# A change to a kernel

A Trainium2 kernel in Tile. Each change is traced through the code before it is run; then its result is given, and at the end why.

## The inputs

From the reference program:

~~~python
D_MODEL = 1024
BATCH = 1
SEQ = 256
DEPTH = 2
CTX_LEN = 256
GRID_W = 64
EPS = 1e-6
MLSTM_HEADS = 4
MLSTM_HEAD_DIM = D_MODEL // 8
MLSTM_WIDTH = MLSTM_HEADS * MLSTM_HEAD_DIM
MLSTM_CHUNK = 128
FORGET_BIAS = 4.0
SGU_GROUPS = 4
SGU_WIDTH = D_MODEL // 4
SGU_CHUNK = 128
CONV_WIDTH = D_MODEL // 4
CONV_K = 31
MIX_WIDTH = MLSTM_WIDTH + SGU_WIDTH + CONV_WIDTH
FFN_HIDDEN = int(math.ceil(8 * D_MODEL / 3 / 256)) * 256
Q_OFF = 0
K_OFF = MLSTM_WIDTH
V_OFF = 2 * MLSTM_WIDTH
O_OFF = 3 * MLSTM_WIDTH
GATE_OFF = 4 * MLSTM_WIDTH
SGU_OFF = GATE_OFF + 4 * MLSTM_HEADS
CONV_OFF = SGU_OFF + 2 * SGU_WIDTH
IN_COLS = CONV_OFF + 2 * CONV_WIDTH
HEAD_DIM = 64
N_HEADS = D_MODEL // HEAD_DIM
HEADS_A = N_HEADS // 2
HEADS_B = N_HEADS - HEADS_A
GQA_GROUP = 4
KV_A = HEADS_A // GQA_GROUP
KV_B = HEADS_B // GQA_GROUP
WINDOW = 128
Q_BLOCK = 128
HEADS_C = D_MODEL // (2 * HEAD_DIM)
FFN_HIDDEN_2 = ((8 * D_MODEL // 3 + 255) // 256) * 256
ROPE_THETA = 10000.0
NEG_INF = -1e30
def setup_inputs(seed=0):
    out = dict(first_inputs(seed))
    for name, value in second_inputs(seed + 1).items():
        if name != "x":
            out[name + "_2"] = value
    return out
def setup_inputs(seed=0):
    import zlib
    import numpy as np
    out = dict(_drawn_inputs(seed))
    spreads = {}
    factors = {'norm1_g': 5.265,
     'mlstm_g': 8.0,
     'sgu_ln_g': 8.0,
     'sgu_ln_b': 8.0,
     'sgu_b': 8.0,
     'conv_b': 8.0,
     'conv_ln_g': 8.0,
     'conv_ln_b': 8.0,
     'norm2_g': 6.511,
     'final_g': 2.76,
     'norm_mix_w_2': 8.0,
     'norm_ffn_w_2': 6.717,
     'ev_qn_a_2': 8.0,
     'ev_kn_a_2': 8.0,
     'ev_qn_b_2': 8.0,
     'ev_kn_b_2': 8.0,
     'ev_sink_a_2': 8.0,
     'od_qn_2': 8.0,
     'od_kn_2': 8.0,
     'od_lq1_2': 64.0,
     'od_lk1_2': 64.0,
     'od_lq2_2': 4.819,
     'od_lk2_2': 53.261,
     'od_subln_2': 64.0}
    for name, (base, spread) in spreads.items():
        noise = np.random.default_rng([zlib.crc32(name.encode()), seed]).standard_normal(out[name].shape)
        drawn = base * np.exp(spread * noise) if base else spread * noise
        out[name] = __import__('jax').numpy.asarray(drawn.astype(out[name].dtype))
    for name, factor in factors.items():
        out[name] = (out[name] * factor).astype(out[name].dtype)
    return out
~~~

## The kernel

This version passes the check below. Parts that the changes do not touch are left out, as marked.

~~~python
import math
from contextlib import ExitStack
import numpy as np
import concourse.bass as bass
import concourse.tile as tile
from concourse import mybir
F32 = mybir.dt.float32
F32R = mybir.dt.float32r
I32 = mybir.dt.int32
AF = mybir.ActivationFunctionType
ALU = mybir.AluOpType
AX = mybir.AxisListType
PSUM = bass.MemoryType.PSUM
D = 1024
KT = 8
T = 512
EPS = 1e-6
HID = 2816
HT = 22
HALF = 11
NEG = -1e30
CTX = (0, 256)
LAT = (256, 512)
ALL = (0, 512)
PV = {}
_off = 0
for _n, _w in (("bq", 4), ("bk", 4), ("bo", 4), ("bu", 2), ("ba", 2), ("bg", 2), ("bi", 1), ("bf", 1),
               ("mg", 4), ("cw", 62), ("cb", 2), ("clg", 2), ("clb", 2)):
    PV[_n] = (_off, _w)
    _off += _w
NPV = _off
RV = {"bv": (0, 512), "bs": (512, 256), "slg": (768, 256), "slb": (1024, 256)}
NRV = 1280
# ... lines 34 to 36 left out
CS = {"ident": (0, 128), "mf": (128, 128), "mb": (256, 128)}
NCS = 384
CG = {"sel": (0, 512), "reset": (512, 512)}
NCG = 1024
GN = {(0, 0, 1): 0, (0, 1, 1): 1, (0, 0, 2): 2, (0, 1, 2): 3, "final": 4,
# ... lines 42 to 44 left out
LOW = -300
SMM = 0
TAIL = 2
HEAD = 2
PTACT = True
MANUAL = False
LATE = 4
RATE = {"ev": 0.6, "evo": 1.5, "od": 1.8}
PE_C = [1, 3, 4]
PACE = {"m1": 1.5, "o": 1.0, "f00": 4.5, "d00": 3.0, "f01": 1.0, "d01": 1.0, "f10": 1.0, "d10": 1.0}
EV = ["k", "v", "qa0", "qa1", "qb0", "qb1"]
OD = ["k0", "q0", "k1", "q1", "k2", "q2", "k3", "q3", "v0", "v1", "v2", "v3"]
class Net:
    def __init__(self, ctx, tc, i, o, dbg=None):
        self.tc, self.nc, self.i, self.o, self.dbg = tc, tc.nc, i, o, dbg or {}
        nc = self.nc
        self.glob = ctx.enter_context(tc.tile_pool(name="glob", bufs=1))
        self.wp = ctx.enter_context(tc.tile_pool(name="wp", bufs=3))
        self.mp = ctx.enter_context(tc.tile_pool(name="mp", bufs=2))
        self.np_ = ctx.enter_context(tc.tile_pool(name="np", bufs=2))
        self.ps = ctx.enter_context(tc.tile_pool(name="ps", bufs=3, space=PSUM))
# ... lines 66 to 69 left out
        self.late = []
        self.bg, self.credit, self.fence = [], 0.0, None
        self.cols = g.tile([128, 4 * KT], F32, name="cols")
        nc.sync.dma_start(out=self.cols, in_=i["ccol"])
        nc.scalar.activation(out=self.cols, in_=self.cols, func=AF.Silu)
        self.cst = g.tile([128, NCS], F32, name="cst")
        nc.sync.dma_start(out=self.cst, in_=i["cst"])
        self.ident = self.C("ident")
        self.gn = g.tile([128, 9, KT], F32, name="gn")
        nc.sync.dma_start(out=self.gn, in_=i["gn"])
        self.mb_t = g.tile([128, 4, 48], F32, name="modb")
        nc.sync.dma_start(out=self.mb_t, in_=i["modb"])
        self.xT = [g.tile([128, T], F32, name=f"xT{k}") for k in range(KT)]
        self.ones = g.tile([128, 128], F32, name="ones")
        nc.vector.memset(self.ones, 1.0)
        self.aH = [g.tile([128, T], F32R, name=f"aH{k}") for k in range(KT)]
        self.aL = [g.tile([128, T], F32R, name=f"aL{k}") for k in range(KT)]
    def C(self, name):
        o, w = CS[name]
        return self.cst[:, o:o + w]
    def cvecs(self, b):
        nc = self.nc
        out = []
        for s in range(2):
            t = self.mp.tile([128, D], F32, tag="cv", name=f"cv{b}{s}")
            nc.sync.dma_start(out=t, in_=self.i["cvec"][2 * b + s:2 * b + s + 1, :].to_broadcast([128, D]))
            nc.scalar.activation(out=t, in_=t, func=AF.Silu)
            out.append(t)
        self.cv = out
    def mod_new(self, b, l):
        self.mod[b, l] = self.glob.tile([128, 2, 48], F32, name=f"mod{b}{l}")
        for w in (1, 2):
            self.modA[b, l, w] = self.glob.tile([128, 2, KT], F32, name=f"modA{b}{l}{w}")
    def mod_gain(self, b, l, c, s):
        wh = 1 if c == 1 else 2
        self.nc.vector.scalar_tensor_tensor(out=self.modA[b, l, wh][:, s, :], in0=self.mvec(b, l, c, s), scalar=1.0,
                                            in1=self.gn[:, GN[b, l, wh], :], op0=ALU.add, op1=ALU.mult)
    def mod_tile(self, b, l, j, streams):
        nc = self.nc
        m = self.mod[b, l]
        w = self.mp.tile([128, D], F32, tag="mw", bufs=2, name=f"mw{b}{l}{j}")
        nc.sync.dma_start(out=w, in_=self.i["modw"][b, l, j])
        for s in streams:
            junk = self.mp.tile([128, D], mybir.dt.bfloat16, tag="junk", bufs=1, name="junk")
            nc.vector.tensor_tensor_reduce(out=junk, in0=w, in1=self.cv[s], scale=1.0, scalar=0.0, op0=ALU.mult, op1=ALU.add,
                                           accum_out=m[:, s, j:j + 1])
        if j % 8 == 7:
            c = j // 8
            for s in streams:
                mv = self.mvec(b, l, c, s)
                nc.vector.tensor_tensor(out=mv, in0=mv, in1=self.mb_t[:, 2 * b + l, 8 * c:8 * c + 8], op=ALU.add)
                if c in (1, 4):
                    self.mod_gain(b, l, c, s)
    def mod_pe(self, c, room=None, between=None):
        nc = self.nc
        pm = self.mm_tile("pm")
        for k in range(KT):
            w = room.tile([128, D], F32, tag="mn", name=f"mn{c}{k}") if room else \
                self.mp.tile([128, D], F32, tag="mw", bufs=2, name=f"mn{c}{k}")
            nc.sync.dma_start(out=w, in_=self.i["modn"][PE_C.index(c), k])
            for h in range(2):
                nc.tensor.matmul(out=pm[32 * h:32 * h + 2, :], lhsT=self.cols[:, 2 * k:2 * k + 2], rhs=w[:, 512 * h:512 * h + 512],
                                 start=k == 0, stop=k == KT - 1)
            if between is not None:
                between(k)
        row = self.mp.tile([128, D], mybir.dt.bfloat16, tag="junk", bufs=1, name="row").bitcast(F32)[0:34, :]
        nc.vector.memset(row, 0.0)
        for h in range(2):
            nc.scalar.copy(out=row[32 * h:32 * h + 2, :], in_=pm[32 * h:32 * h + 2, :])
        p = self.mm_tile("pmt")
        for j in range(4):
            nc.tensor.transpose(out=p[:, 34 * j:34 * j + 34], in_=row[:, 128 * j:128 * j + 128], identity=self.ident[0:34, 0:34])
        pv = p[:, 0:136].rearrange("p (j m) -> p j m", j=4)
        for s in range(2):
            for h in range(2):
                j0 = 8 * c + 4 * h
                nc.vector.tensor_tensor(out=self.mod[0, 0][:, s, j0:j0 + 4], in0=pv[:, :, 32 * h + s], in1=self.mb_t[:, 0, j0:j0 + 4], op=ALU.add)
            if c in (1, 4):
                self.mod_gain(0, 0, c, s)
    def mod_first(self):
        for k in range(KT):
            self.nc.sync.dma_start(out=self.xT[k], in_=self.i["xT"][:, k, :])
        with self.tc.tile_pool(name="mf", bufs=4) as mf:
            self.mod_pe(1, mf, lambda k: self.mod_tile(0, 0, k, (0, 1)))
    def mod_queue(self, b, l, tiles, streams):
        for j in tiles:
            self.bg.append((len(streams), lambda j=j: self.mod_tile(b, l, j, streams)))
    def work(self, n):
        self.credit = min(self.credit + n, 2.0 * n + 2.0)
        while self.bg and self.credit >= self.bg[0][0]:
            c, fn = self.bg.pop(0)
            self.credit -= c
            if self.fence is None or c == 0:
                fn()
            else:
                with self.tc.issue_after(self.fence):
                    fn()
    def flush(self):
        while self.bg:
            self.work(2.0)
    def mvec(self, b, l, c, s):
        return self.mod[b, l][:, s, 8 * c:8 * c + 8]
    def rsq(self, x, n, scale):
        nc = self.nc
        t_ = lambda nm: self.np_.tile([128, 8], F32, tag=nm, name=nm)[:, :n]
        a, u, y = t_("nw_a"), t_("nw_u"), t_("nw_y")
        ts, tt, stt = nc.vector.tensor_scalar, nc.vector.tensor_tensor, nc.vector.scalar_tensor_tensor
        ts(out=a, in0=x, scalar1=scale, scalar2=EPS, op0=ALU.mult, op1=ALU.add)
        ts(out=u.bitcast(I32), in0=a.bitcast(I32), scalar1=1, scalar2=None, op0=ALU.logical_shift_right)
        ts(out=y.bitcast(I32), in0=u.bitcast(I32), scalar1=-1, scalar2=0x5F3759DF, op0=ALU.mult, op1=ALU.add)
        for _ in range(3):
            tt(out=u, in0=y, in1=y, op=ALU.mult)
            stt(out=u, in0=u, scalar=-0.5, in1=a, op0=ALU.mult, op1=ALU.mult)
            stt(out=y, in0=u, scalar=1.5, in1=y, op0=ALU.add, op1=ALU.mult)
        return y
    def rstd_rows(self, sqs, n, scale, pc, pb):
        nc = self.nc
        nt = n // 128
        for t in range(nt):
            for i, sq in enumerate(sqs):
                nc.tensor.matmul(out=pc[:, t:t + 1], lhsT=sq[:, 128 * t:128 * t + 128], rhs=self.ones[:, 0:1],
                                 start=i == 0, stop=i == len(sqs) - 1)
        y = self.rsq(pc[:, :nt], nt, scale)
        dg = self.np_.tile([128, T], F32, tag="dg", bufs=1, name="dg")
        for t in range(nt):
            nc.vector.tensor_scalar(out=dg[:, 128 * t:128 * t + 128], in0=self.ident, scalar1=y[:, t:t + 1], scalar2=None, op0=ALU.mult)
        nc.tensor.matmul(out=pb[:, :n], lhsT=self.ones, rhs=dg[:, :n], start=True, stop=True)
    def rstd(self, src, cols, pc, pb):
# ... lines 198 to 201 left out
        for k in range(KT):
            sq = self.np_.tile([128, 256], F32, tag="sq", bufs=3, name="sq")
            nc.scalar.activation(out=sq[:, :n], in_=src[k][:, c0:c1], func=AF.Square)
            if k == KT - 1:
                break
            if acc is None:
                acc = sq
            else:
                a2 = self.np_.tile([128, 256], F32, tag="sqa", name="sqa")
# ... lines 211 to 213 left out
    def norm(self, src, cols, A, B, room=None):
        nc = self.nc
        c0, c1 = cols
        n = c1 - c0
        with ExitStack() as ctx:
            if room is None:
                pp = ctx.enter_context(self.tc.tile_pool(name="nps", bufs=1, space=PSUM))
                room = lambda nm: pp.tile([128, T], F32, name=nm)
            pc, pb = room("npc"), room("npb")
            self.rstd(src, cols, pc, pb)
            for k in range(KT):
                t = self.np_.tile([128, 256], F32, tag="xn", name="xn")[:, :n]
                hi, lo = self.aH[k][:, c0:c1], self.aL[k][:, c0:c1]
                b = B[:, k:k + 1]
                nc.vector.scalar_tensor_tensor(out=t, in0=src[k][:, c0:c1], scalar=A[:, k:k + 1], in1=pb[:, :n],
                                               op0=ALU.mult, op1=ALU.mult)
                nc.scalar.activation(out=hi, in_=t, func=AF.Identity, bias=b, scale=1.0)
                last = nc.vector.scalar_tensor_tensor(out=lo, in0=t, scalar=b, in1=hi, op0=ALU.add, op1=ALU.subtract)
            self.fence = last.ins
    def split_plain(self, x, hi, lo):
        self.nc.scalar.copy(out=hi, in_=x)
        self.nc.vector.tensor_tensor(out=lo, in0=x, in1=hi, op=ALU.subtract)
    def weights(self, src, n=1024):
        nc = self.nc
        pool, tg = self.wsrc[self.wcount % len(self.wsrc)]
        self.wcount += 1
        kw = {} if not tg else {"bufs": 1}
        raw = pool.tile([128, 1024], F32, tag="raw" + tg, name="raw", **kw)
        nc.sync.dma_start(out=raw[:, :n], in_=src)
        hi = pool.tile([128, 1024], F32R, tag="hi" + tg, name="whi", **kw)
        nc.scalar.copy(out=hi[:, :n], in_=raw[:, :n])
        lo = pool.tile([128, 1024], F32R, tag="lo" + tg, name="wlo", **kw)
        nc.vector.tensor_tensor(out=lo[:, :n], in0=raw[:, :n], in1=hi[:, :n], op=ALU.subtract)
        return hi, lo
    def more_weights(self, pool, n):
        self.wsrc = [(self.wp, "")] * 3 + [(pool, f"x{j}") for j in range(n)]
        self.wcount = 0
    def less_weights(self):
        self.wsrc = [(self.wp, "")]
    def mm3(self, out, wh, wl, xh, xl, start, stop):
        mm = self.nc.tensor.matmul
        mm(out=out, lhsT=wh, rhs=xh, start=start, stop=False)
        mm(out=out, lhsT=wh, rhs=xl, start=False, stop=False)
        mm(out=out, lhsT=wl, rhs=xh, start=False, stop=stop)
    def accA(self, outs, ws, xs, cols, first=True, last=True):
        c0, c1 = cols
        H, L = xs
        n = len(H)
        for k in range(n):
            q = slice(128 * k, 128 * k + 128)
            for out, w in zip(outs, ws):
                self.mm3(out, w[0][:, q], w[1][:, q], H[k][:, c0:c1], L[k][:, c0:c1], first and k == 0, last and k == n - 1)
    def accB(self, out, ws, t):
        for k in range(KT):
            w, q = ws[k // 4], slice(256 * (k % 4), 256 * (k % 4) + 256)
            xh, xl = self.aH[k][:, 128 * t:128 * t + 128], self.aL[k][:, 128 * t:128 * t + 128]
            self.mm3(out, xh, xl, w[0][:, q], w[1][:, q], k == 0, k == KT - 1)
    def mm_tile(self, name="mm"):
        return self.ps.tile([128, T], F32, tag="mm", name=name)
    @staticmethod
    def order(n, colsets, head, tail):
        if len(colsets) == 1:
            return [(j, colsets[0]) for j in range(n)]
        out = [(j, c) for c in colsets for j in range(head)]
        out += [(j, ALL) for j in range(head, n - tail)]
        out += [(j, c) for c in colsets for j in range(n - tail, n)]
        return out
    def residual(self, j, ps, cols, gains):
        nc = self.nc
        c0, c1 = cols
        for s, (a, b) in ((1, CTX), (0, LAT)):
            a, b = max(a, c0), min(b, c1)
            if a < b:
                nc.vector.scalar_tensor_tensor(out=self.xT[j][:, a:b], in0=ps[:, a - c0:b - c0],
                                               scalar=gains[s][:, j:j + 1], in1=self.xT[j][:, a:b],
                                               op0=ALU.mult, op1=ALU.add)
    def out_proj(self, src, colsets, gains, pace, after=None):
        ws = {}
        for j, cols in self.order(KT, colsets, 0, TAIL):
            if j not in ws:
                ws[j] = self.weights(src[j])
            n = cols[1] - cols[0]
            p = self.mm_tile("po")
            self.accA([p[:, :n]], [ws[j]], (self.aH, self.aL), cols)
            self.residual(j, p, cols, gains)
            if after is not None and j == KT - 1 and cols == CTX:
                after()
            self.work(pace)
    def ffn(self, gu, dn, colsets, gains, phase, after=None):
        nc = self.nc
        pace, pace_d = PACE.get("f" + phase, 0), PACE.get("d" + phase, 0)
        both = len(colsets) == 2
        with self.tc.tile_pool(name="ffn", bufs=1) as fp:
            self.more_weights(fp, 2)
            w_h = T if both else 256
            off = 0 if both else 256
            hs = []
            for hf in range(2):
                tg = "" if both else str(hf) + "_"
                hH = [fp.tile([128, w_h], F32R, tag=f"hH{tg}{i}", name=f"hH{i}") for i in range(HALF)]
                hL = [fp.tile([128, w_h], F32R, tag=f"hL{tg}{i}", name=f"hL{i}") for i in range(HALF)]
                hs.append((hH, hL))
                ws = {}
                for i, cols in self.order(HALF, colsets, HEAD if hf == 0 else 0, 0):
                    if i not in ws:
                        ws[i] = [self.weights(gu[hf * HALF + i, e]) for e in range(2)]
                    c0, c1 = cols
                    n = c1 - c0
                    pg, pu = self.mm_tile("pg"), self.mm_tile("pu")
                    xs = (self.aH, self.aL)
                    if i == 0 and hf == 0:
                        self.accA([pg[:, :n], pu[:, :n]], ws[i], xs, cols)
                    else:
                        self.accA([pg[:, :n]], [ws[i][0]], xs, cols)
                        self.accA([pu[:, :n]], [ws[i][1]], xs, cols)
                    sg = fp.tile([128, T], F32, tag="sg", bufs=2, name="sg")
                    nc.scalar.activation(out=sg[:, :n], in_=pg[:, :n], func=AF.Silu)
                    h = fp.tile([128, T], F32, tag="hf", bufs=2, name="hf")
                    nc.vector.tensor_tensor(out=h[:, :n], in0=pu[:, :n], in1=sg[:, :n], op=ALU.mult)
                    self.split_plain(h[:, :n], hH[i][:, c0 - off:c1 - off], hL[i][:, c0 - off:c1 - off])
                    self.work(pace * n / w_h)
                if both:
                    self.down([dn[hf]], colsets, gains, [(hH, hL)], pace_d, hf == 1, after)
            if not both:
                self.down([dn[0], dn[1]], colsets, gains, hs, pace_d, False)
        self.less_weights()
    def down(self, dns, colsets, gains, hs, pace, skew, after=None):
        both = len(colsets) == 2
        ws = {}
        todo = [(q, a, b) for q in range(len(dns)) for a, b in ((0, 6), (6, HALF))]
        for j, cols in (self.order(KT, colsets, 0, TAIL if skew else 0) if both else [(j, LAT) for j in range(KT)]):
            c0, c1 = cols if both else (0, 256)
            p = self.mm_tile("pd")
            for n, (q, a, b) in enumerate(todo):
                if (j, n) not in ws:
                    ws[j, n] = self.weights(dns[q][j][:, 128 * a:128 * b], 128 * (b - a))
                H, L = hs[q]
                self.accA([p[:, :c1 - c0]], [ws[j, n]], (H[a:b], L[a:b]), (c0, c1), n == 0, n == len(todo) - 1)
            self.residual(j, p, cols, gains)
            if skew and after is not None and j == KT - 1 and cols == CTX:
                after()
            self.work(pace)
    def mixer1(self, l, pace):
        nc, tc = self.nc, self.tc
        last = l == 1
        with ExitStack() as ctx:
            mx = ctx.enter_context(tc.tile_pool(name="mx", bufs=1))
            pp = ctx.enter_context(tc.tile_pool(name="pp", bufs=1, space=PSUM))
            pv = mx.tile([128, NPV], F32, name="pv")
            nc.sync.dma_start(out=pv, in_=self.i["pv1"][l])
            sel = mx.tile([128, 512], F32, name="sel")
            nc.sync.dma_start(out=sel, in_=self.i["cstg"][:, 0:512])
            rv = mx.tile([128, NRV], F32, name="rv")
            nc.sync.dma_start(out=rv, in_=self.i["rv1"][l:l + 1, :].to_broadcast([128, NRV]))
            sgb = mx.tile([128, 2, 128], F32, name="sgb")
            nc.sync.dma_start(out=sgb, in_=self.i["sgub"][l])
            sws = mx.tile([128, 4, 128], F32, name="sws")
            nc.sync.dma_start(out=sws, in_=self.i["sguw"][l])
            def V(name, j=0):
                return pv[:, PV[name][0] + j:PV[name][0] + j + 1]
            def R(name):
                return rv[:, RV[name][0]:RV[name][0] + RV[name][1]]
            def temp(name):
                return mx.tile([128, T], F32, tag="tmp", bufs=2, name=name)
            qT = mx.tile([128, 4, T], F32, name="qT")
            kT = mx.tile([128, 4, T], F32, name="kT")
            va = mx.tile([128, 4, 4, 129], F32, name="va")
            nc.vector.memset(va[:, :, :, 128:129], 1.0)
            so = [mx.tile([128, T], F32, name=f"so{h}") for h in range(4)]
            uT = [mx.tile([128, T], F32, name=f"uT{h}") for h in range(2)]
            vs = mx.tile([128, 4, 256], F32, name="vs")
            cv = [mx.tile([128, T], F32, name=f"cv{h}") for h in range(2)]
            pc = [mx.tile([128, 286], F32, name=f"pc{h}") for h in range(2)]
            px0 = mx.tile([128, 4, 94], F32, name="px0")
            px1 = mx.tile([128, 640], F32, name="px1")
            if not last:
                for h in range(2):
                    nc.vector.memset(pc[h][:, 0:15], 0.0)
# ... lines 392 to 396 left out
            RT = mx.tile([128, T], F32, name="RT")
            MW = mx.tile([128, T], F32, name="MW")
            cols = mx.tile([128, 4, 100], F32, name="cols")
            en = mx.tile([128, 4, 36], F32, name="en")
            xc = LAT if last else ALL
            c0, c1 = xc
            n_x = c1 - c0
            toks = (2, 3) if last else (0, 1, 2, 3)
            def interior(j):
                lat = px0[:, :, 15:79] if j == 0 else px1[:, 192:448].rearrange("p (r w) -> p r w", r=4)
                return pc[j][:, 15:271], lat
            def rows4(ap):
                return ap.rearrange("p (r w) -> p r w", r=4)
# ... lines 410 to 461 left out
            with tc.tile_pool(name="gp", bufs=1) as gp:
                G = gp.tile([36, T], F32, name="G")
                FG = gp.tile([36, T], F32, name="FG")
                reset = gp.tile([36, T], F32, name="reset")
# ... lines 466 to 473 left out
                tmp = gp.tile([36, T], F32, name="g_t")
# ... lines 475 to 480 left out
                bc = gp.tile([36, T], F32, name="bc")
# ... lines 482 to 486 left out
                d0 = gp.tile([36, T], F32, name="d0")
# ... lines 488 to 491 left out
                M = MW[0:36, :]
# ... lines 493 to 498 left out
                mi = gp.tile([36, 4], F32, name="mi")
# ... lines 500 to 506 left out
                for c in range(4):
                    p = self.ps.tile([128, T], F32, tag="aux", bufs=1, name="ptr")
# ... lines 509 to 511 left out
            tp = ctx.enter_context(tc.tile_pool(name="tp", bufs=1))
            Cst = [tp.tile([128, 4, 129], F32, name=f"Cst{d_}") for d_ in range(2)]
            hs, sts = {}, {}
            def tokens(c):
                return slice(128 * c, 128 * c + 128)
            def big(name, bufs=2):
                return tp.tile([128, 4, 128], F32, tag=name, bufs=bufs, name=name)
            def step(c, d_, first, update, output):
# ... lines 520 to 522 left out
                def spread(r):
                    pb = pp.tile([128, 4, 128], F32, tag="bc", name="pb")
                    for h in range(4):
                        nc.tensor.matmul(out=pb[:, h, :], lhsT=sel[r:r + 4, 128 * h:128 * h + 128], rhs=MW[r:r + 4, tokens(c)],
                                         start=True, stop=True)
                    return pb
                pb = spread(row)
                E = big("E")
# ... lines 531 to 535 left out
                if not first:
# ... lines 537 to 539 left out
                    dec = tp.tile([128, 4], F32, tag="dec", bufs=2, name="dec")
                    nc.vector.tensor_copy(out=dec, in_=wb[:, :, tl])
                if update:
                    p = self.ps.tile([128, T], F32, tag="aux", bufs=1, name="pkn")
# ... lines 544 to 548 left out
                if output:
                    if c not in sts:
                        sts.clear()
                        st = pp.tile([128, 4, 128], F32, tag="st", name="st")
# ... lines 553 to 559 left out
                    nm = pp.tile([128, 4, 256], F32, tag="nu", name="nm")
# ... lines 561 to 564 left out
                    den = tp.tile([128, 4], F32, tag="den", bufs=2, name="den")
# ... lines 566 to 576 left out
                if update:
                    U = pp.tile([128, 4, 256], F32, tag="nu", name="U")
# ... lines 579 to 586 left out
            def post(c):
# ... lines 588 to 590 left out
                ss = tp.tile([128, 4], F32, tag="pss", bufs=2, name="pss")
# ... lines 592 to 594 left out
                p = self.ps.tile([128, T], F32, tag="aux", bufs=1, name="pht")
# ... lines 596 to 601 left out
            def taps(ct, out, src_, ks_):
                for n_, k_ in enumerate(ks_):
                    w = V("cw", ct * 31 + k_)
                    if n_ == 0:
                        nc.vector.tensor_scalar(out=out, in0=src_(k_), scalar1=w, scalar2=V("cb", ct), op0=ALU.mult, op1=ALU.add)
                    else:
                        stt(out=out, in0=src_(k_), scalar=w, in1=out, op0=ALU.mult, op1=ALU.add)
            def conv(ct):
                if not last:
                    taps(ct, cv[ct][:, 0:256], lambda k_: pc[ct][:, k_:k_ + 256], range(31))
                if ct == 0:
                    taps(0, rows4(cv[0][:, 256:512]), lambda k_: px0[:, :, k_:k_ + 64], range(31))
                else:
                    taps(1, cv[1][:, 256:512], lambda k_: px1[:, 64 * (k_ - 12):64 * (k_ - 12) + 256], range(12, 19))
            def conv_norm():
                p = self.ps.tile([128, T], F32, tag="aux", bufs=1, name="pcm")
# ... lines 618 to 625 left out
                pc_ = self.ps.tile([128, T], F32, tag="aux", bufs=1, name="pcv")
                pb_ = pp.tile([128, T], F32, tag="bc", name="pcb")
# ... lines 628 to 631 left out
            def sgu_norm():
# ... lines 633 to 635 left out
                mv = tp.tile([128, 4, 2], F32, name="mv")
                for t in toks:
                    st6 = tp.tile([128, 6], F32, tag="st6", bufs=2, name="st6")
# ... lines 639 to 647 left out
            def sgu_mix(ct):
                p = self.ps.tile([128, T], F32, tag="aux", bufs=1, name="psg")
# ... lines 650 to 673 left out
            def mods():
                if not last:
                    for c in PE_C[1:]:
                        with tc.high_priority(offset=LOW):
                            self.mod_pe(c)
# ... lines 679 to 683 left out
    def rows2(self, mx):
        rows = mx.tile([128, NR2], F32, name="rows")
        self.nc.sync.dma_start(out=rows, in_=self.i["rv2"].to_broadcast([128, NR2]))
        self.rot = mx.tile([128, 256], F32, name="rot")
        self.nc.sync.dma_start(out=self.rot, in_=self.i["rot"])
        return rows
    def tables(self, mx, rows, names, tag, scale=1.0):
        nc = self.nc
        n = len(names)
        C = mx.tile([128, 2, n, 64], F32, name=f"tC{tag}")
        S = mx.tile([128, 2, n, 64], F32, name=f"tS{tag}")
        W = mx.tile([128, n, 64], F32, name=f"tW{tag}")
# ... lines 696 to 705 left out
        if n == 1:
            C, S, W = C.to_broadcast([128, 2, 4, 64]), S.to_broadcast([128, 2, 4, 64]), W.to_broadcast([128, 4, 64])
        return C, S, W.unsqueeze(1).to_broadcast([128, 2, 4, 64])
    def ahead(self, srcs):
        nxt = None
        for src in srcs:
            w, nxt = nxt, self.weights(src)
            if w is not None:
                yield w
        yield nxt
# ... lines 716 to 730 left out
    def fill_late(self, n):
        fs, self.late = self.late[:n], self.late[n:]
        for f in fs:
            for _ in f():
                yield 0.43
    def stream(self, *parts):
        for part in parts:
            n, had = 0, len(self.late)
            for c in part:
                yield c
                n += 1
                if n == LATE and had:
                    yield from self.fill_late(had)
            if had and n < LATE:
                yield from self.fill_late(had)
    def weave(self, main, fill, rate):
        debt = 0.0
        for c in main:
            debt += c * rate
            while debt > 0.0:
                d = next(fill, None)
                if d is None:
                    break
                debt -= d
    def drain(self, fill):
        for _ in fill:
            pass
    @staticmethod
    def pipe(units):
        seq = []
        for u in list(units) + [None] * 4:
            seq.append(u)
            for st, lag in ((0, 0), (1, 2), (2, 3), (3, 4)):
                if len(seq) > lag and seq[-1 - lag] is not None:
                    f, cost = seq[-1 - lag][st]
                    if f is not None:
                        f()
                        yield cost
    def qk(self, mx, pp, p, tab, rotate, kind, dst):
        nc = self.nc
        C, S, W = tab
        sq = mx.tile([128, 8, 64], F32, tag="q_sq", bufs=1, name="q_sq")
        nc.scalar.activation(out=sq, in_=p.rearrange("p (g d) -> p g d", d=64), func=AF.Square)
        ss = mx.tile([128, 8], F32, tag="q_ss", bufs=2, name="q_ss")
        nc.vector.tensor_reduce(out=ss, in_=sq, axis=AX.X, op=ALU.add)
        y = self.rsq(ss, 8, 1.0 / 64.0)
        t1 = mx.tile([128, 8, 64], F32, tag="q_t1", bufs=2, name="q_t1")
# ... lines 778 to 787 left out
        if kind == "q":
            st = mx.tile([128, 8, 2, 64], F32R, tag="q_st", bufs=2, name="q_st")
            nc.scalar.copy(out=st[:, :, 0, :], in_=t1)
            nc.vector.tensor_tensor(out=st[:, :, 1, :], in0=t1, in1=st[:, :, 0, :], op=ALU.subtract)
            def late():
                for t in range(2):
                    self.turned(pp, [st[:, 4 * t + h, :, :] for h in range(4)], dst[:, :, 128 * t:128 * t + 128])
                    yield
            return late
        sts = []
        for t in range(2):
            st = mx.tile([128, 4, 4, 64], F32R, tag="q_st", bufs=2, name="k_st")
# ... lines 800 to 803 left out
        def late():
            for t in range(2):
                for e in range(2):
                    self.turned(pp, [sts[t][:, h, 2 * e:2 * e + 2, :] for h in range(4)], dst[e][:, :, 128 * t:128 * t + 128])
                    yield
        return late
    def turn_tile(self, pp, name):
        self.tcount = 1 - self.tcount
        if self.tcount:
            return pp.tile([128, 4, 128], F32, tag="pt", name=name)
        return self.ps.tile([128, T], F32, tag="aux", bufs=1, name=name).rearrange("p (h d) -> p h d", h=4)
    def turned(self, pp, srcs, dst):
        nc = self.nc
        pt = self.turn_tile(pp, "ptq")
        for h, a in enumerate(srcs):
            nc.tensor.transpose(out=pt[:, h, :], in_=a.bitcast(F32).rearrange("p e d -> p (e d)"), identity=self.ident)
        nc.scalar.copy(out=dst, in_=pt)
    def scores(self, pp, q, ks, n):
        self.scount += 1
        S = self.mm_tile("S") if SMM and self.scount % SMM == 0 else pp.tile([128, T], F32, tag="S", bufs=2, name="S")
        nc = self.nc
        nc.tensor.matmul(out=S[:, :n], lhsT=q, rhs=ks[0][:, :n], start=True, stop=False)
        nc.tensor.matmul(out=S[:, :n], lhsT=q, rhs=ks[1][:, :n], start=False, stop=True)
        return S
    def transposed(self, mx, pp, P, nk, on_act):
        nc = self.nc
        pt = self.turn_tile(pp, "ptp")
        for kc in range(nk):
            nc.tensor.transpose(out=pt[:, kc, :], in_=P[:, 128 * kc:128 * kc + 128], identity=self.ident)
        PT = mx.tile([128, 4, 128], F32, tag="P", bufs=5, name="PT")
        (nc.scalar.copy if on_act else nc.vector.tensor_copy)(out=PT[:, :nk, :], in_=pt[:, :nk, :])
        return PT
    def even(self):
        nc, tc = self.nc, self.tc
        with ExitStack() as ctx:
            mx = ctx.enter_context(tc.tile_pool(name="mx", bufs=1))
            pp = ctx.enter_context(tc.tile_pool(name="pp", bufs=1, space=PSUM))
# ... lines 841 to 845 left out
            nsink = mx.tile([128, 8], F32, name="nsink")
            nc.vector.tensor_scalar(out=nsink, in0=sink, scalar1=-1.0, scalar2=None, op0=ALU.mult)
            ks = [mx.tile([128, 4, T], F32R, name=f"ks{e}") for e in range(2)]
            vN = mx.tile([128, 4, 256], F32, name="vN")
            y32 = [mx.tile([128, T], F32, name=f"y32_{k}") for k in range(KT)]
# ... lines 851 to 854 left out
            def chunk(nme, toks):
                if nme[0] == "q" and nme not in qs:
                    qs[nme] = mx.tile([128, 4, T], F32R, tag="qs", bufs=2, name="qs")
                def done(pr, p):
                    sl = slice(256 * pr, 256 * pr + 256)
                    if nme == "v":
                        nc.scalar.copy(out=vN[:, 2 * pr:2 * pr + 2, :], in_=p.rearrange("p (t d) -> p t d", t=2))
                    elif nme == "k":
                        return self.qk(mx, pp, p, tabs["k"], pr == 1, "k", [k_[:, :, sl] for k_ in ks])
                    else:
                        return self.qk(mx, pp, p, tabs[nme[:2]], pr == 1, "q", qs[nme][:, :, sl])
                return self.chunk(ws, toks, done)
            mf, mb = self.C("mf"), self.C("mb")
            def units(g, t):
                nk = 2 if t < 2 else 4
                n = 128 * nk
                G = {}
                def unit(e):
                    h = 4 * g + e
                    U = {}
                    def first():
                        if e == 0:
                            G["sm"] = mx.tile([128, 4], F32, tag="sm", bufs=3, name="sm")
                            G["nm"] = mx.tile([128, 4], F32, tag="nmx", bufs=3, name="nmx")
                        S = self.scores(pp, qs[EV[2 + g]][:, e, 128 * t:128 * t + 128], [k_[:, g, :] for k_ in ks], n)
# ... lines 880 to 886 left out
                        U["P"] = mx.tile([128, T], F32, tag="P", bufs=5, name="P")
                        nc.scalar.activation(out=U["P"][:, :n], in_=S[:, :n], func=AF.Exp, bias=m1, scale=1.0,
                                             accum_out=G["sm"][:, e:e + 1])
                    def second():
                        U["PT"] = self.transposed(mx, pp, U["P"], nk, PTACT or e % 2)
                    def third():
                        if e == 0:
                            G["po"] = pp.tile([128, 4, 64], F32, tag="po", name="pov")
# ... lines 895 to 901 left out
                        if g < 2:
                            es = mx.tile([128, 4], F32, tag="es", bufs=2, name="es")
# ... lines 904 to 907 left out
                        G["oN"] = mx.tile([128, 4, 64], F32, tag="oN", bufs=2, name="oN")
                        nc.vector.tensor_tensor(out=G["oN"], in0=po, in1=sm.unsqueeze(2).to_broadcast([128, 4, 64]), op=ALU.mult)
                    def fourth():
                        pt = self.turn_tile(pp, "pto")
                        for a in range(2):
                            nc.tensor.transpose(out=pt[:, a, :], in_=G["oN"][:, 2 * a:2 * a + 2, :].rearrange("p h d -> p (h d)"),
                                                identity=self.ident)
                            nc.scalar.copy(out=y32[2 * g + a][:, 128 * t:128 * t + 128], in_=pt[:, a, :])
                    return (first, 0.11 * nk), (second, 0.06 * nk), (third, 0.21 * nk), (fourth if e == 3 else None, 0.15)
                return [unit(e) for e in range(4)]
            def split(cols):
                c0, c1 = cols
                for k in range(KT):
                    self.split_plain(y32[k][:, c0:c1], self.aH[k][:, c0:c1], self.aL[k][:, c0:c1])
            with ExitStack() as man:
# ... lines 923 to 935 left out
                self.layer_norm(1, 0, 2, CTX, lambda nm: pp.tile([128, T], F32, tag="S", bufs=2, name=nm))
                self.drain(self.out_stream(ws, range(KT), LAT, self.gains(1, 0, 1)))
    def out_stream(self, ws, js, cols, gains):
        n = cols[1] - cols[0]
        for j in js:
            p = self.mm_tile("po")
            w = next(ws)
            for k in range(KT):
                q = slice(128 * k, 128 * k + 128)
                self.mm3(p[:, :n], w[0][:, q], w[1][:, q], self.aH[k][:, cols[0]:cols[1]], self.aL[k][:, cols[0]:cols[1]], k == 0, k == KT - 1)
                if k % 2:
                    yield 0.64
            self.residual(j, p, cols, gains)
    def odd(self):
        nc, tc = self.nc, self.tc
        lam_init = 0.8 - 0.6 * math.exp(-0.3 * 1)
        with ExitStack() as ctx:
            mx = ctx.enter_context(tc.tile_pool(name="mx", bufs=1))
            pp = ctx.enter_context(tc.tile_pool(name="pp", bufs=1, space=PSUM))
            rows = self.rows2(mx)
            tabs = {"k": self.tables(mx, rows, ("ok",), "k"), "q": self.tables(mx, rows, ("oq",), "q", 0.125)}
            lam = mx.tile([128, 2], F32, name="lam")
            lj = mx.tile([128, 64], F32, name="lj")
# ... lines 959 to 963 left out
            nlam = mx.tile([128, 1], F32, name="nlam")
            nc.vector.tensor_tensor(out=nlam, in0=lam[:, 1:2], in1=lam[:, 0:1], op=ALU.subtract)
            nc.vector.tensor_scalar(out=nlam, in0=nlam, scalar1=-lam_init, scalar2=None, op0=ALU.add)
            sub = mx.tile([128, 128], F32, name="sub")
            o, w_ = R2["sub"]
            nc.vector.tensor_scalar(out=sub, in0=rows[:, o:o + w_], scalar1=1.0 - lam_init, scalar2=None, op0=ALU.mult)
            y32 = [mx.tile([128, 256], F32, name=f"y32_{k}") for k in range(KT)]
            lim = float(np.finfo(np.float32).max) / 4096.0
            K = {}
            ws = self.ahead([self.i["win3"][2 * OD.index(f"{n}{j}") + e] for j in range(4) for n in "kqv" for e in range(2)]
                            + [self.i["wout"][3][j] for j in range(KT)])
            def chunk(nme, j):
                sl = lambda pr: slice(256 * pr, 256 * pr + 256)
                if nme == "k":
                    ks = K["k", j] = [mx.tile([128, 4, T], F32R, tag=f"ks{e}", bufs=2 if e == 0 else 1, name=f"ks{e}") for e in range(2)]
                    return self.chunk(ws, (0, 1, 2, 3), lambda pr, p: self.qk(mx, pp, p, tabs["k"], pr == 1, "k", [k_[:, :, sl(pr)] for k_ in ks]))
                if nme == "q":
                    q = K["q", j] = mx.tile([128, 4, 256], F32R, tag="qs", bufs=1, name="qs")
                    return self.chunk(ws, (2, 3), lambda pr, p: self.qk(mx, pp, p, tabs["q"], True, "q", q))
                vN = K["v", j] = mx.tile([128, 4, 256], F32, tag="vN", bufs=2, name="vN")
                def done(pr, p):
                    nc.scalar.copy(out=vN[:, 2 * pr:2 * pr + 2, :], in_=p.rearrange("p (t d) -> p t d", t=2))
                return self.chunk(ws, (0, 1, 2, 3), done)
            def units(j, t):
                G = {}
                def unit(e):
                    U = {"P": []}
                    def first(a):
                        if a == 0:
                            U["sm"] = mx.tile([128, 2], F32, tag="sm", bufs=4, name="sm")
                            U["nm"] = mx.tile([128, 2], F32, tag="nmx", bufs=4, name="nmx")
                        S = self.scores(pp, K["q", j][:, 2 * e + a, 128 * t:128 * t + 128], [k_[:, 2 * e + a, :] for k_ in K["k", j]], T)
                        m1 = U["nm"][:, a:a + 1]
                        nc.vector.tensor_reduce(out=m1, in_=S, axis=AX.X, op=ALU.max, negate=True)
                        P = mx.tile([128, T], F32, tag="P", bufs=5, name="P")
                        nc.scalar.activation(out=P, in_=S, func=AF.Exp, bias=m1, scale=1.0, accum_out=U["sm"][:, a:a + 1])
                        U["P"].append(P)
                        if a == 0:
                            return
# ... lines 1003 to 1007 left out
                    def second():
                        U["PT"] = self.transposed(mx, pp, U["P"][0], 4, True)
                    def third():
                        if e == 0:
                            G["po"] = pp.tile([128, 2, 128], F32, tag="po", name="pov")
# ... lines 1013 to 1018 left out
                        ab = mx.tile([128, 2, 128], F32, tag="ab", bufs=1, name="ab")
# ... lines 1020 to 1022 left out
                        ss = mx.tile([128, 2], F32, tag="o_ss", bufs=2, name="o_ss")
                        nc.vector.tensor_reduce(out=ss, in_=ab, axis=AX.X, op=ALU.add)
                        ok = mx.tile([128, 2], F32, tag="o_ok", bufs=2, name="o_ok")
# ... lines 1026 to 1029 left out
                        oN = G["oN"] = mx.tile([128, 2, 128], F32, tag="oN", bufs=2, name="oN")
                        nc.vector.tensor_tensor(out=oN, in0=po, in1=ok.unsqueeze(2).to_broadcast([128, 2, 128]), op=ALU.mult)
                        nc.vector.tensor_tensor(out=oN, in0=oN, in1=sub.unsqueeze(1).to_broadcast([128, 2, 128]), op=ALU.mult)
                    def fourth():
                        pt = self.turn_tile(pp, "pto")
                        for a in range(2):
                            nc.tensor.transpose(out=pt[:, a, :], in_=G["oN"][:, a, :], identity=self.ident)
                            nc.scalar.copy(out=y32[2 * j + a][:, 128 * t:128 * t + 128], in_=pt[:, a, :])
                    no = (None, 0.0)
                    return [((lambda: first(0)), 0.43), no, no, no], [((lambda: first(1)), 0.43), (second, 0.21), (third, 0.86), (fourth if e else None, 0.15)]
                return [x for e in range(2) for x in unit(e)]
            with ExitStack() as man:
# ... lines 1042 to 1052 left out
                for k in range(KT):
                    self.split_plain(y32[k], self.aH[k][:, 256:512], self.aL[k][:, 256:512])
                self.drain(self.out_stream(ws, range(KT), LAT, self.gains(1, 1, 1)))
    def layer_norm(self, b, l, which, cols, room=None):
        sh = 0 if which == 1 else 3
        s = 1 if cols == CTX else 0
        self.norm(self.xT, cols, self.modA[b, l, which][:, s, :], self.mvec(b, l, sh, s), room)
    def gains(self, b, l, which):
        c = 2 if which == 1 else 5
        return [self.mvec(b, l, c, s) for s in range(2)]
    def dumpx(self, name):
        if name in self.dbg:
            for k in range(KT):
                self.nc.sync.dma_start(out=self.dbg[name][:, k, :], in_=self.xT[k])
    def dumpa(self, name):
        if name in self.dbg:
            for k in range(KT):
                for a in range(0, T, 256):
                    t = self.np_.tile([128, 256], F32, tag="xn", name="dbg")
                    self.nc.vector.tensor_tensor(out=t, in0=self.aH[k][:, a:a + 256], in1=self.aL[k][:, a:a + 256], op=ALU.add)
                    self.nc.sync.dma_start(out=self.dbg[name][:, k, a:a + 256], in_=t)
    def run(self, stop=None):
        nc, i = self.nc, self.i
        both = [CTX, LAT]
        for b in range(2):
            for l in range(2):
                self.mod_new(b, l)
        self.cvecs(0)
        self.mod_first()
        self.mod_queue(0, 0, range(16, 24), (0, 1))
        for c in both:
            self.layer_norm(0, 0, 1, c)
        self.mixer1(0, PACE["m1"])
        self.flush()
        self.mod_queue(0, 0, range(40, 48), (0, 1))
        self.mod_queue(0, 1, range(0, 16), (0, 1))
        self.mod_queue(0, 1, range(16, 48), (0,))
        self.bg.append((0, lambda: self.cvecs(1)))
        self.mod_queue(1, 0, range(48), (0, 1))
        self.mod_queue(1, 1, range(0, 16), (0, 1))
        self.mod_queue(1, 1, range(16, 48), (0,))
        self.out_proj(i["wout"][0], both, self.gains(0, 0, 1), PACE["o"], lambda: self.layer_norm(0, 0, 2, CTX))
        self.layer_norm(0, 0, 2, LAT)
        self.ffn(i["wgu"][0], i["wdn"][0], both, self.gains(0, 0, 2), "00", lambda: self.layer_norm(0, 1, 1, CTX))
        self.dumpx("x00")
        if stop == "x00":
            return
        self.layer_norm(0, 1, 1, LAT)
        self.dumpa("h01")
        self.mixer1(1, 0)
        self.dumpa("y01")
        for k in range(KT):
            nc.sync.dma_start(out=self.xT[k][:, 0:256], in_=i["ctx2T"][:, k, :])
        self.out_proj(i["wout"][1], [LAT], self.gains(0, 1, 1), 0)
        self.layer_norm(0, 1, 2, LAT)
        self.layer_norm(1, 0, 1, CTX)
        self.ffn(i["wgu"][1], i["wdn"][1], [LAT], self.gains(0, 1, 2), "01")
# ... lines 1110 to 1112 left out
        with self.tc.tile_pool(name="nps", bufs=1, space=PSUM) as pp:
            pc = pp.tile([128, T], F32, name="npc")
            pb = pp.tile([128, T], F32, name="npb")
            self.rstd(self.xT, LAT, pc, pb)
            for k in range(KT):
                nc.vector.scalar_tensor_tensor(out=self.xT[k][:, 256:512], in0=self.xT[k][:, 256:512],
                                               scalar=self.gn[:, GN["final"], k:k + 1], in1=pb[:, :256], op0=ALU.mult, op1=ALU.mult)
        self.dumpx("xf")
        self.layer_norm(1, 0, 1, LAT)
        self.dumpa("h10")
        self.even()
        self.dumpx("xa10")
        self.layer_norm(1, 0, 2, LAT)
        self.ffn(i["wgu"][2], i["wdn"][2], both, self.gains(1, 0, 2), "10", lambda: self.layer_norm(1, 1, 1, CTX))
        self.dumpx("x10")
        if stop == "x10":
            return
        self.flush()
        self.layer_norm(1, 1, 1, LAT)
        self.odd()
        self.layer_norm(1, 1, 2, LAT)
        self.ffn(i["wgu"][3], i["wdn"][3], [LAT], self.gains(1, 1, 2), "11")
        for k in range(KT):
            nc.sync.dma_start(out=self.o["out"][:, k, :], in_=self.xT[k][:, 256:512])
def lay(inp):
    f = lambda n: np.asarray(inp[n], dtype=None)
    out = {}
    tT = lambda a: a.T.reshape(KT, 128, -1).transpose(1, 0, 2)
    out["xT"] = np.concatenate([tT(f("ctx")[0]), tT(f("x")[0])], axis=2)
    out["ctx2T"] = tT(f("ctx_2")[0])
# ... lines 1143 to 1149 left out
    out["modb"] = mb.transpose(2, 0, 1)
    col = lambda v: v.reshape(-1, 128).T
    gn = [f("norm1_g")[0], f("norm1_g")[1], f("norm2_g")[0], f("norm2_g")[1], f("final_g"),
          f("norm_mix_w_2")[0], f("norm_mix_w_2")[1], f("norm_ffn_w_2")[0], f("norm_ffn_w_2")[1]]
# ... lines 1154 to 1171 left out
    cl = np.tile(np.arange(64, dtype=np.float32), rows)
# ... lines 1173 to 1177 left out
    out["rot"] = np.concatenate([cc, ss], axis=1)
    chunk = lambda w: w.reshape(KT, 128, -1).transpose(1, 0, 2)
    halves = lambda w: chunk(w).reshape(128, 2, 1024).transpose(1, 0, 2)
    Q, K, V, O, GT, SG, CV = 0, 512, 1024, 1536, 2048, 2064, 2576
    base = {"q": Q, "k": K, "o": O, "u": SG, "a": CV, "g": CV + 256}
    wins, pvs, rvs = [], [], []
    for l in range(2):
        w, b = f("w_in")[l], f("b_in")[l]
        zw, zb = np.zeros((D, 28), np.float32), np.zeros((28,), np.float32)
        gi = lambda n: w[:, GT + 4 * n:GT + 4 * n + 4]
        bi = lambda n: b[GT + 4 * n:GT + 4 * n + 4]
        gates = np.concatenate([gi(0), zw, gi(2), zw, gi(1), zw, gi(3), zw], axis=1)
        def tile_(t):
            if t == "gates":
                return gates
            o = base[t[0]] + 128 * int(t[1])
            return w[:, o:o + 128]
        arr = []
        for t in IN1:
# ... lines 1197 to 1199 left out
            else:
                arr.append(chunk(tile_(t)).reshape(128, 1024))
        wins.append(np.stack(arr))
        z92 = np.zeros((92,), np.float32)
# ... lines 1204 to 1237 left out
def build(tc, i, o, dbg=None, stop=None):
    with ExitStack() as ctx:
        Net(ctx, tc, i, o, dbg).run(stop)
def kernel(**inputs):
# ... lines 1242 to 1245 left out
    for name, a in lay(inputs).items():
        arrays["in_" + name] = a
        i[name] = nc.dram_tensor("in_" + name, a.shape, mybir.dt.from_np(a.dtype), kind="ExternalInput").ap()
    o = {"out": nc.dram_tensor("out_0", (128, KT, 256), F32, kind="ExternalOutput").ap()}
# ... lines 1250 to 1255 left out
~~~

## The check

Each version is built for the chip and then run in the instruction-level simulator with its race detector on. The run must end, and the outputs must be finite and agree with the reference within bounds. A version can fail by a data race, a semaphore race, a deadlock, NaN or inf, wrong values, a read of memory that it has not written, or a refusal by the build. The simulator fills memory that was never written with NaN and refuses most reads of bytes that still belong to an earlier tile. Tile gives a tile its slot at its first write; tiles of one tag take their slots in the order in which the code first writes them, while other ready work may be reordered; a deadlock over slots is found when the kernel is built.

## Change 1, to the kernel above

~~~diff
--- before.py
+++ after.py
@@ -44,6 +44,7 @@
        "o0", "o1", "o2", "o3"]
 LOW = -300
 SMM = 0
+STOP = 3
 TAIL = 2
 HEAD = 2
 PTACT = True
@@ -335,6 +336,8 @@
                 if both:
                     self.down([dn[hf]], colsets, gains, [(hH, hL)], pace_d, hf == 1, after)
             if not both:
+                if after is not None:
+                    after()
                 self.down([dn[0], dn[1]], colsets, gains, hs, pace_d, False)
         self.less_weights()
     def down(self, dns, colsets, gains, hs, pace, skew, after=None):
@@ -352,7 +355,8 @@
             self.residual(j, p, cols, gains)
             if skew and after is not None and j == KT - 1 and cols == CTX:
                 after()
-            self.work(pace)
+            if j < KT - STOP:
+                self.work(pace)
     def mixer1(self, l, pace):
         nc, tc = self.nc, self.tc
         last = l == 1
@@ -1105,8 +1109,7 @@
             nc.sync.dma_start(out=self.xT[k][:, 0:256], in_=i["ctx2T"][:, k, :])
         self.out_proj(i["wout"][1], [LAT], self.gains(0, 1, 1), 0)
         self.layer_norm(0, 1, 2, LAT)
-        self.layer_norm(1, 0, 1, CTX)
-        self.ffn(i["wgu"][1], i["wdn"][1], [LAT], self.gains(0, 1, 2), "01")
+        self.ffn(i["wgu"][1], i["wdn"][1], [LAT], self.gains(0, 1, 2), "01", lambda: self.layer_norm(1, 0, 1, CTX))
         self.dumpx("x01")
         if stop == "x01":
             return
~~~

### Trace

1. The diff, hunk by hunk.
 - `STOP = 3`: a new module constant.
 - `ffn`: in the `not both` branch, `after()` is called after both gate/up halves and before `down`.
 - `down`: `self.work(pace)` runs only for `j < KT - STOP`, so for j = 0..4. This touches the background queue `self.bg`, hence `mod` and `modA`.
 - `run`: `layer_norm(1, 0, 1, CTX)` moves from before ffn "01" into it as `after`. It writes `aH`/`aL` columns 0:256 and opens the PSUM pool "nps".

2. Does the moved norm disturb ffn "01"? The gate loop reads `aH[k][:, 256:512]` and `down` reads `hH`/`hL`; the norm writes columns 0:256. `residual` with LAT writes `xT` columns 256:512 while the norm reads 0:256, filled earlier by the `ctx2T` DMAs. These column ranges are disjoint.

3. Space for the moved norm: "nps" holds two [128, 512] fp32 tiles, one 2 KiB bank each. `ps` has "mm" with 3 slots and "aux" with 1, so 4 + 2 = 6 of 8 banks. The passing ffn "00" opens the same pool inside `down` beside the same pools. No new SBUF tag appears.

4. What does the removed pacing feed? `mod_queue` fills `self.bg` after the flush following mixer 0. Cumulative costs:
 - (0,0) tiles 40..47: 16
 - (0,1) 0..15: 48
 - (0,1) 16..47: 80
 - `cvecs(1)`: 0
 - (1,0) 0..47: 176
 - (1,1) 0..15: 208
 - (1,1) 16..47: 240
 
 `work(n)` adds n and pops while `credit >= cost`. Leftover stays below 2, so the cap `2.0 * n + 2.0` loses nothing once the queue is busy. Credit carried from the mixer is cut to 4 by the first `work(1.0)`, so it adds at most 3.

5. Credit with the change.
 - `out_proj`, pace 1.0, order of 6 ALL + 4 half steps: 10.
 - ffn "00" half 0: 4 × 2.25 + 9 × 4.5 = 49.5. Its `down`: 5 × 3.0 = 15 (was 24).
 - Half 1: 11 × 4.5 = 49.5. Its `down`: 5 × 3.0 = 15 (was 30).
 - Running total 139 (was 163).
 - Mixer 1 and the second `out_proj` have pace 0.
 - ffn "01": 22 gate steps of 1.0, total 161, then 5 in `down`, total 166 (was 193).

6. First readers against those totals.
 - `layer_norm(0, 1, 1, CTX)` needs 48; 139 have been given.
 - The moved `layer_norm(1, 0, 1, CTX)` needs (1,0) tiles 0..15, cumulative 112; 161 given.
 - `even` needs `gains(1, 0, 1)` at 128 and `modA[1, 0, 2]` after tile 39 at 160; 166 given.
 - `gains(1, 0, 2)`, read at the first residual of ffn "10", needs tile 47 at 176. Half 0 of "10" gives 4 × 0.5 + 9 × 1.0 = 11, total 177. This holds with a margin of one.

7. Does `layer_norm(1, 1, 1, CTX)`, the `after` of ffn "10", still find its gains? It fires in the second `down` at `j == KT - 1 and cols == CTX`. From 177: first `down` 5 × 1.0 makes 182, half 1 gives 11, total 193. In the second `down`, j = 0..4 give 5, total 198; j = 5, (6, CTX) and (7, CTX) give nothing. The need is 208. Even with the carried 3, the total is at most 201.

8. In tiles: (198 − 176) / 2 = 11, so (1,1) tiles 0..10 are issued, at most 0..11 with the carry. `mod_tile` adds the bias and calls `mod_gain` only at `j % 8 == 7`. The shift c = 0 closes at tile 7. The gain c = 1 closes at tile 15, which is not issued. `modA[1, 1, 1]` therefore has no write before `A[:, k:k + 1]` is read as a scalar in `norm`.

9. Does anything rescue it? `self.flush()` stands after ffn "10" and before `layer_norm(1, 1, 1, LAT)`, too late for the CTX call. Before the change the total at that point was 193 + 11 + 8 + 11 + 7 = 230, above 208. Parts of `even`, `chunk` and `run` are left out; no printed line there calls `work`, and `even()` takes no pace. Tile's dependencies follow program order, so the later write cannot serve the earlier read.

10. Weighing: the moved norm is sound, and the other mod readers are met, one of them by a single unit. The shortened pacing leaves `modA[1, 1, 1]` unwritten at its first read, on every schedule, since the order is fixed in the Python trace. The forecast is a read of never-written memory; NaN in the output would be its consequence if the read itself were let through.

Verdict before the run: it reads memory that it has not written, or goes out of bounds (chance of passing: 4 in 100).

### Result

The version read memory that it had not written, or went out of bounds.

~~~text
RuntimeError: Attempt to read data for sbuf tensor modA111_115 (id: 45) accessed memory that's uninitialized
~~~

## Trying a fix

Steps 7 and 8 found this fault. `modA111_115` is `modA[1, 1, 1]`, unwritten when `after` of ffn "10" runs, because `if j < KT - STOP:` starves the queue. A repair must supply 42 units after 166; raising `PACE` for "10" keeps `STOP` and the moved norm.

~~~diff
--- before.py
+++ after.py
@@ -53,5 +53,5 @@
 RATE = {"ev": 0.6, "evo": 1.5, "od": 1.8}
 PE_C = [1, 3, 4]
-PACE = {"m1": 1.5, "o": 1.0, "f00": 4.5, "d00": 3.0, "f01": 1.0, "d01": 1.0, "f10": 1.0, "d10": 1.0}
+PACE = {"m1": 1.5, "o": 1.0, "f00": 4.5, "d00": 3.0, "f01": 1.0, "d01": 1.0, "f10": 1.5, "d10": 1.5}
 EV = ["k", "v", "qa0", "qa1", "qb0", "qb1"]
 OD = ["k0", "q0", "k1", "q1", "k2", "q2", "k3", "q3", "v0", "v1", "v2", "v3"]
~~~

From 166, ffn "10" gives 16.5 + 7.5 + 16.5 + 7.5 before its `after`, total 214 against a need of 208. The first residual of "10" sees 182.5 against 176. The cap on `credit` exceeds any leftover, and `flush` issues the rest. No tile or tag is added. The remaining risk is a fault of the moved norm that the early read hid, such as one in left-out lines; it looks small. Chance of passing: 91 in 100.

The patched version passed the check.

The pass confirms that the gain is now traced before its reader, which cures the fault; that the moved norm is sound was also borne out, though the patched version was not run on a chip. "A repair must supply 42 units after 166" is too narrow: pacing raised before that point, as in `"d00"`, would lift the 166 itself and serve too, and so would a `self.flush()` before ffn "10". The patch gives up sparser pacing in ffn "10", and its margin of 6 rests on counted credit.

## Why change 1 failed

The rule comes from the check: for most reads, that of a gain as a scalar in `norm` among them, a tile must be written in trace order before it is read. Nothing in `norm` asks whether its gain has been traced; before the change only the total of paced credit ensured it, 230 against 208, since the next `self.flush()` comes later. Without the last calls of each `down` that total is 198.

A chip would be harmed too (not run): stale SBUF bytes would scale the CTX half of `aH`/`aL`, which `odd` uses for keys and values.

The trace in hindsight. The forecast was right. Steps 7 and 8 decided it, and their sums and needs hold when recounted. Step 9 leaned on left-out lines holding no call of `work`; the message settles that for this gain. The readers inside `even` in step 6 did not need it, since a further call could only have added credit. The message also fits step 6: no earlier `mod` reader was reported first. The patched version passed with the moved norm and `STOP = 3` in place, which bears out steps 2 and 3.

To carry over. When a change drops or moves calls that pace a background queue, sum the credit up to each first reader of what the queue writes, and check whether a flush stands before that reader or after it.
